# A change to a kernel

A Trainium2 kernel in raw Bass. Each change is traced through the code before it is run; then its result is given, and at the end why.

## The inputs

From the reference program:

~~~python
D_MODEL = 2048
BATCH = 1
SEQ = 256
DEPTH = 1
MIX_WIDTH = D_MODEL
RWKV_WIDTH = MIX_WIDTH // 2
RWKV_HEAD = 64
RWKV_HEADS = RWKV_WIDTH // RWKV_HEAD
DECAY_LORA = 64
AAA_LORA = 64
GATE_LORA = 160
RWKV_LN_EPS = 64e-5
ATT_WIDTH = MIX_WIDTH - RWKV_WIDTH
ATT_HEAD = 128
ATT_HEADS = ATT_WIDTH // ATT_HEAD
ATT_KV_HEADS = 2
IDX_HEADS = 16
IDX_HEAD = 64
TOPK_MAX = 256
Q_BLOCK = 128
ROPE_THETA = 500000.0
N_MEM = 256
CROSS_HEADS = 4
CROSS_HEAD = 128
D_FF = 4 * D_MODEL
NORM_EPS = 1e-5
RWKV_SPLITS = (RWKV_WIDTH, RWKV_WIDTH, RWKV_WIDTH, DECAY_LORA, AAA_LORA, GATE_LORA)
ATT_SPLITS = (ATT_WIDTH, ATT_KV_HEADS * ATT_HEAD, ATT_KV_HEADS * ATT_HEAD,
              IDX_HEADS * IDX_HEAD, IDX_HEAD, IDX_HEADS)
RWKV_COLS = sum(RWKV_SPLITS)
ATT_COLS = sum(ATT_SPLITS)
IN_COLS = RWKV_COLS + ATT_COLS
GRID_W = 64
CTX_LEN = 256
N_MIXERS = 3
N_MOD = 6
EPS = 1e-6
NEG_INF = -1e30
D_FF_2 = 5632
FFN_CONV = 3
CHUNK = 128
A_WIDTH = 2 * D_MODEL
A_GROUPS = 16
NA_HEADS = 16
def setup_inputs(seed=0):
    out = dict(first_inputs(seed))
    for name, value in second_inputs(seed + 1).items():
        if name != "x":
            out[name + "_2"] = value
    return out
def setup_inputs(seed=0):
    import zlib
    import numpy as np
    out = dict(_drawn_inputs(seed))
    spreads = {}
    factors = {'a0': 3.11,
     'k_k': 3.615,
     'lnx_w': 5.928,
     'lnx_b': 6.297,
     'norm_cross': 8.0,
     'norm_mem': 8.0,
     'norm_mlp': 7.546,
     'ffn_conv_b_2': 5.219}
    for name, (base, spread) in spreads.items():
        noise = np.random.default_rng([zlib.crc32(name.encode()), seed]).standard_normal(out[name].shape)
        drawn = base * np.exp(spread * noise) if base else spread * noise
        out[name] = jnp.asarray(drawn.astype(out[name].dtype))
    for name, factor in factors.items():
        out[name] = (out[name] * factor).astype(out[name].dtype)
    return out
~~~

## The kernel

This version passes the check below. Parts that the changes do not touch are left out, as marked.

~~~python
from contextlib import ExitStack
import numpy as np
import concourse.bass as bass
from concourse import mybir
F32 = mybir.dt.float32
F32R = mybir.dt.float32r
I32 = mybir.dt.int32
U8 = mybir.dt.uint8
ALU = mybir.AluOpType
ACT = mybir.ActivationFunctionType
AX_X = mybir.AxisListType.X
P = 128
T = 256
D = 2048
DC = D // P
# ... lines 16 to 29 left out
ADA_MLP = 128
# ... lines 31 to 41 left out
NPAR = _n
# ... lines 43 to 49 left out
class Steps:
    def __init__(self, sems, names):
        self.sems, self.names, self.next = sems, names.split(), [0] * len(sems)
    def wait(self, eng, g, i, name):
        eng.wait_ge(self.sems[g], len(self.names) * i + self.names.index(name) + 1)
    def done(self, ins, g, name):
        assert self.names[self.next[g]] == name, (self.names[self.next[g]], name)
        self.next[g] = (self.next[g] + 1) % len(self.names)
        ins.then_inc(self.sems[g], 1)
def make_mixers(nc, at, sem, A, K, e):
    proj, par, col, one, ps, ident, act_in = (e[x] for x in "proj par col one ps ident act_in".split())
# ... lines 61 to 78 left out
    W = 9 * K
    OP = OR + 36 * K
# ... lines 81 to 86 left out
    sg = temps("sg", [P, T], OT0 + 4 * K, 6 * K, OP + 4 * K, W)
# ... lines 88 to 162 left out
    def sync(sp):
        for g in lanes:
            sp.wait_ge(CD.sems[g], RWKV_ALL)
# ... lines 166 to 179 left out
    def gpsimd(pool):
        k = [0]
        def link(ins):
            ins.then_inc(tab_p, 1)
            k[0] += 1
            pool.wait_ge(tab_p, k[0])
# ... lines 186 to 192 left out
        pool.dma_start(posi[:, :], A["pos"].to_broadcast([P, T])).then_inc(pos_in, 16)
        pool.wait_ge(pos_in, 16)
        pool.wait_ge(e["par_in"], 16)
        pool.wait_ge(e["xn_ready"], 16)
# ... lines 197 to 250 left out
    def bank(i, g, what):
        return ps[:, BANKS[i > 0][what](g), :]
# ... lines 253 to 295 left out
    def scalar(act):
# ... lines 297 to 355 left out
        for g in lanes:
            act.wait_ge(CD.sems[g], RWKV_ALL)
# ... lines 358 to 377 left out
    def index_scalar(act, n):
# ... lines 379 to 392 left out
        if n == 70:
            ID.wait(act, 0, 0, "k0q")
            act.wait_ge(e["sh_done"], MIXED.index(T_K + 1) + 1)
# ... lines 396 to 415 left out
    def index_vector(dve, n):
        def d(name, ins, chain=False):
# ... lines 418 to 471 left out
        if n == 72:
            dve.wait_ge(mk_in, 32)
            dve.tensor_scalar(omka, col("k_a", 0, RWT), -1.0, 1.0, ALU.mult, ALU.add).then_inc(pre_d, 1)
# ... lines 475 to 485 left out
        if n == 88:
            dve.wait_ge(e["sh_done"], MIXED.index(T_R + 1) + 1)
            bonus_d(dve, 0)
        if n == 94:
            dve.wait_ge(e["sh_done"], MIXED.index(T_V + 1) + 1)
# ... lines 491 to 494 left out
        def jd(name, ins, chain=False):
# ... lines 496 to 590 left out
    def pd(dve, i, g, name, ins, chain=False):
# ... lines 592 to 600 left out
    def inverse_k_d(dve, i):
        for g in lanes:
            q = 2 * (i % 2) + g
            PA.wait(dve, g, i, "root")
# ... lines 605 to 611 left out
    def decay_sum_d(dve, i):
        for g in lanes:
            PA.wait(dve, g, i, "sg")
# ... lines 615 to 630 left out
            pd(dve, i, g, "at", dve.scalar_tensor_tensor(chunks(ar[q][:, 0, :]), chunks(kk[i][g][:, :]), -1.0, e1[q][:, :, 0:CH],
                                                    ALU.mult, ALU.mult))
# ... lines 633 to 643 left out
        def cd(i, g, name, ins, chain=False):
# ... lines 645 to 741 left out
        def hd_(name, ins, chain=False):
# ... lines 743 to 791 left out
    def spread(pe, out, x):
        for b in range(2):
            for hd in range(2):
                ins = pe.matmul(out[rows(hd), b * P:(b + 1) * P], x[:, 2 * b + hd:2 * b + hd + 1].to_broadcast([P, CH]), ident[:, :],
                         start=True, stop=True)
        return ins
    def spread_k_t(pe, i):
        for g in lanes:
            PD.wait(pe, g, i, "kv")
# ... lines 801 to 806 left out
    def turn_t(pe, i):
        for g in lanes:
# ... lines 809 to 817 left out
            for b in range(2):
                pe.transpose(bank(i, g, "tv")[:, b * P:(b + 1) * P], bk[q][:, 1, b * P:(b + 1) * P], ident[:, :])
                ins = pe.transpose(bank(i, g, "tv")[:, T + b * P:T + (b + 1) * P],
                                   tiles(2 * i + g)[2][:, b * P:(b + 1) * P], ident[:, :])
            PT.done(ins, g, "tr")
    def tensor(pe):
        mm = pe.matmul
        four = [(hd, b) for hd in range(2) for b in range(2)]
        def start(i):
# ... lines 827 to 854 left out
            for g in lanes:
                CD.wait(pe, g, i, "x0")
                for u, (hd, b) in enumerate(four):
# ... lines 858 to 861 left out
        def product(i, lv):
            for g in lanes:
# ... lines 864 to 866 left out
                for u, (hd, b) in enumerate(four):
# ... lines 868 to 882 left out
        def applied(i):
            for g in lanes:
                CD.wait(pe, g, i, "x5")
                CA.wait(pe, g, i, "zw")
                for u, (hd, b) in enumerate(four):
# ... lines 888 to 903 left out
            for g in lanes:
                for c in range(3):
                    o, b = rows(c % 2), c // 2
                    bank = 4 * g + (0 if c == 1 else 3)
                    n_at = (1, 1, 2)[c] * CH
                    for hd in range(2):
                        f = rows(hd)
                        if c:
                            mm(ps[f, bank, 0:CH], pa[g][o, hd, b, 0:CH], tm[i][g][o, 0, b, f], start=True, stop=True)
                        mm(ps[f, bank, n_at:n_at + CH], tm[i][g][o, 0, b, f], pa[g][o, hd, b, CH:P], start=True, stop=False)
                        ins = mm(ps[f, bank, n_at:n_at + CH], tm[i][g][o, 1, b, f], tm[i][g][o, 2, b, f], start=False, stop=True)
# ... lines 915 to 933 left out
        def tail(i):
# ... lines 935 to 943 left out
            for g in lanes:
                CD.wait(pe, g, i, "vi")
                CT.done(spread(pe, ps[:, 4 * g + 1, T:2 * T], rv[g][:, 4:8]), g, "vb")
# ... lines 947 to 956 left out
        def turned_p(k):
# ... lines 958 to 962 left out
            for b in range(3):
                ins = pe.transpose(ps[:, 4 * (k % 2) + 1, b * P:(b + 1) * P], sm[k % 4][:, b * P:(b + 1) * P], ident[:, :])
# ... lines 965 to 1013 left out
    return dict(sync=sync, gpsimd=gpsimd, scalar=scalar, vector=vector, tensor=tensor, loads=loads,
                late_loads=late_loads, lora_act=lora_act, index_scalar=index_scalar,
                index_vector=index_vector, index_tensor=index_tensor, lo=HD.sems[0], lo_all=len(HD.names))
def schedule(loop, iters, lens, split, evac, primed=False, ahead=None, aside=None, tail_first=False):
    S, R = sum(lens), RING + 1
    due, end = {}, 0
    for g, ln in enumerate(lens):
# ... lines 1021 to 1054 left out
def staged(t, *stages):
    for s, f in enumerate(stages):
# ... lines 1057 to 1063 left out
class Lin:
    def __init__(self, n0, g0, lens, iters):
        self.n0, self.g0, self.lens, self.iters, self.S = n0, g0, lens, iters, sum(lens)
# ... lines 1067 to 1070 left out
    def group(self, i, g):
        return self.g0 + i * len(self.lens) + g
    def tile(self, i, g, t):
        return 4 * self.group(i, g) + t
    def bank(self, g, t):
        return 4 * ((self.g0 + g) % 2) + t
def build(nc, A, out):
# ... lines 1078 to 1080 left out
    def sems(names):
        return [sem(x) for x in names.split()]
# ... lines 1083 to 1085 left out
    K = 1024
    def at(name, shape, off, dt=F32, end=None):
        size = 4
        for d in shape[1:]:
            size *= d
        assert off + size <= (room if end is None else end), (name, off, size)
        return nc.alloc_sbuf_tensor_at(name, shape, dt, offset=base + off)
    O_RAW, O_HI, O_LO, O_XN, O_ACT, O_P = 16 * K, 32 * K, 48 * K, 64 * K, 96 * K, 128 * K
    O_KV = O_P + (NT * TW * 4 + 31) // 32 * 32
    O_ADA = O_KV + 8 * K
    O_PAR = O_ADA + 8 * K
    O_TMP = O_PAR + (NPAR * 4 + 31) // 32 * 32
    h = at("h", [P, DC, T], 0)
# ... lines 1099 to 1101 left out
    xn = at("xn", [P, DC, 2 * T], O_XN, F32R)
    act_in = at("act_in", [P, DC, 2 * T], O_ACT, F32R)
    proj = at("proj", [P, NT, TW], O_P)
    kv = at("kv", [P, 8, T], O_KV)
    adaw = at("adaw", [P, 2, SLOT], O_ADA)
    par = at("par", [P, NPAR], O_PAR)
    hl = at("hl", [P, 4, T], O_TMP)
# ... lines 1109 to 1115 stand in the diff
    silu_c = at("silu_c", [P, DC], O_TMP + 11 * K + 512)
    zero = at("zero", [P, 1], O_TMP + 11 * K + 576)
    pick = at("pick", [P, 31], O_TMP + 11 * K + 608)
    ada = at("ada", [P, 16, 512], O_P)
    memx = at("memx", [P, DC, T], O_KV)
    sqm = at("sqm", [P, 4, T], O_P)
    ssm = at("ssm", [P, T], O_P + 4 * K)
    nx = at("nx", [P, 2, T], O_P + 5 * K)
# ... lines 1124 to 1129 left out
    sg = at("sg", [P, T], O_P + 36 * K)
    adaq = at("adaq", [P, 2, SLOT], O_KV)
    adb = at("adb", [P, 8, 512], O_P + 32 * K)
    ada_land = [adaw[:, 0, :], adaw[:, 1, :], adaq[:, 0, :], adaq[:, 1, :]]
    vtk = at("vtk", [P, AWC // 2, 2, T], O_P)
    vmix = at("vmix", [P, AWC, T], O_P)
    wst = at("wst", [P, 16, P], O_ACT + 24 * K)
    wsr = [at("wsr0", [P, 16, P], O_KV), at("wsr1", [P, 16, P], O_ADA)]
# ... lines 1138 to 1143 stand in the diff
    fin = at("fin", [P, DC, T], O_P + 16 * K)
    ps = ctx.enter_context(nc.psum_tensor("ps", [P, 8, 512], F32))
    def col(name, j=0, n=1):
        c = COL[name] + j
        return par[:, bass.ds(c, n)] if not isinstance(c, int) else par[:, c:c + n]
    def one(x):
        return x.rearrange("p a c -> p (a c)")
    L, n, g = {}, 0, 0
    for name, it, lens in [("w_in", 6, [8, 8]), ("mix_out", 1, [8] * 4), ("kv", 1, [8, 8]), ("q", 1, [8]),
                           ("o", 1, [2] * 4), ("mlp", 4, [8] * 8), ("a_v", 4, [8, 8]), ("a_uo", 2, [8] * 8),
                           ("ffn", 2, [8] * 12), ("ffn_tail", 1, [8] * 6 + [6] * 4)]:
        L[name] = Lin(n, g, lens, it)
# ... lines 1156 to 1159 left out
    AHEAD = {"mix_out": "kv", "kv": "q", "q": "o", "o": "mlp", "mlp": "a_v", "a_v": "a_uo", "a_uo": "ffn",
             "ffn": "ffn_tail"}
    TAIL_FIRST = ("q", "o", "mlp", "a_uo")
    w_landed = [sem(f"w_landed{r}") for r in range(RING)]
    x_in = [sem(f"x_in{q}") for q in range(4)]
    ada_landed = [sem(f"ada_landed{r}") for r in range(4)]
    hi_done, lo_done, slot_used, tile_done, hl_done, evac_done = sems(
        "hi_done lo_done slot_used tile_done hl_done evac_done")
    ada_sum, ada_red, row_done, mod_done = sems("ada_sum ada_red row_done mod_done")
# ... lines 1169 to 1175 stand in the diff
    mb_done, sh_done, omu_done = sems("mb_done sh_done omu_done")
    m_t, m_a, m_d = sems("m_t m_a m_d")
    y_done, y_sum, s_done, pads = sems("y_done y_sum s_done pads")
    NORM = {nm: k for k, nm in enumerate(["mix", "mem", "cross", "mlp", "final", "g0", "g1", "out"])}
    SQ, k = {}, 0
    for nm, c in [("mix", 16), ("mem", 16), ("cross", 16), ("mlp", 16), ("final", 32), ("g1", 16),
                  ("out", 16)]:
        SQ[nm] = (k, k + c)
        k += c
    XP = {nm: 16 * k for k, nm in enumerate(["mix", "mem", "cross", "mlp", "g0", "g1"])}
    HS = {"mix_out": (0, "cross"), "o": (16, "mlp"), "mlp": (32, "final"), "a_uo": (96, "g1"),
# ... lines 1187 to 1192 stand in the diff
    loaded = []
    def preload(act, func):
        k = len(loaded)
        loaded.append(func)
        act.activation(scr[:, k:k + 1], zero[:, :], func)
    def apart(eng):
        eng.nop(nofuse=True)
    mixer = make_mixers(nc, at, sem, A, K, dict(O_HI=O_HI, O_ACT=O_ACT, O_KV=O_KV, proj=proj, par=par,
                                                col=col, one=one, ps=ps, ident=ident, act_in=act_in,
# ... lines 1202 to 1212 stand in the diff
    FT = {"ffn": 0, "ffn_tail": 64}
    FC = {"ffn": 0, "ffn_tail": 32}
    def tile_wait(eng, lin, i, g, t):
        if t < 3:
            eng.wait_ge(tile_done, 3 * lin.group(i, g) + t + 1)
# ... lines 1218 to 1275 left out
    def cross_tensor(pe):
        for k in range(4):
            for b in range(2):
                ins = pe.matmul(ps[:, k, b * T:(b + 1) * T], qx[:, k, b * P:(b + 1) * P], kv[:, k, :], start=True, stop=True)
            XT.done(ins, 0, f"s{k}")
        def turned(k):
# ... lines 1282 to 1284 left out
            for b in range(2):
                for m in range(2):
                    ins = pe.transpose(ps[:, 4 + k % 2, (2 * m + b) * P:(2 * m + b + 1) * P], sx[:, k, b, m * P:(m + 1) * P],
                                       ident[:, :])
# ... lines 1289 to 1300 left out
    v_summed, v_root, v_scaled, w_scaled, mixed, shaped = sems("v_summed v_root v_scaled w_scaled mixed shaped")
    uo = L["a_uo"]
    MIX_AT = [(0, 4), (1, 3), (2, 3), (3, 3)]
    def mix_bank(k):
        return uo.bank(k + 1, 0)
# ... lines 1306 to 1314 left out
    def rstd_vector(dve):
        n = [0]
        def link(ins):
            ins.then_inc(v_summed, 1)
            n[0] += 1
            dve.wait_ge(v_summed, n[0])
        total, half_x, root, y, y2 = (avs[:, k, :] for k in range(5))
        dve.wait_ge(v_done, 16)
        link(dve.tensor_reduce(total, ssq[:, :, :], AX_X, ALU.add))
        link(dve.tensor_scalar(half_x, total, -0.5 / 4096, -0.5 * EPS_2, ALU.mult, ALU.add))
        dve.wait_ge(v_root, 1)
        link(dve.reciprocal(y, root))
        link(dve.tensor_tensor(y2, y, y, ALU.mult))
        link(dve.tensor_tensor(y2, y2, half_x, ALU.mult))
        link(dve.scalar_tensor_tensor(y, y2, 1.5, y, ALU.add, ALU.mult))
# ... lines 1330 to 1333 left out
    def shape(dve, k):
        for gr in range(4 * k, 4 * k + 4):
            dve.wait_ge(mixed, gr + 1)
            for q in range(2):
                dve.scalar_tensor_tensor(
                    vmix[:, 2 * gr + q, :].rearrange("p (n t) -> p n t", n=2),
                    ps[:, mix_bank(k) + gr % 4, q * T:(q + 1) * T].rearrange("p (n t) -> p n t", n=2),
                    col("g_v", 2 * gr + q), bsb[:, gr:gr + 1, :].to_broadcast([P, 2, P]), ALU.mult, ALU.add)\
                   .then_inc(shaped, 1)
    def mixing(pe, g, s):
# ... lines 1344 to 1347 left out
        k = MIX_AT.index((g, s))
        pe.wait_ge(w_scaled, k + 1)
        pe.wait_ge(v_scaled, k + 1)
        pe.wait_ge(evac_done, 8 + 4 * (uo.g0 + g))
# ... lines 1352 to 1359 left out
    def _(sp):
# ... lines 1361 to 1374 left out
        first = L["mix_out"].n0
# ... lines 1376 to 1389 left out
        mlp, a_v, uo = L["mlp"], L["a_v"], L["a_uo"]
        stream(first + 4, mlp.n0 + 4)
        stream_with_ada(mlp.n0, 0, ADA_MLP)
        stream(a_v.n0, a_v.n0 + 4)
        stream_with_ada(a_v.n0, ADA_MLP, ADA_V)
        stream(uo.n0, uo.n0 + 68)
        sp.wait_ge(mixed, 16)
        stream_with_ada(uo.n0 + 64, ADA_MLP + ADA_V, ADA_V)
        stream(L["ffn"].n0, NSLOT)
        for q in range(4):
            sp.wait_ge(fin_done, 4 * q + 4)
            sp.dma_start(out[:, 4 * q:4 * q + 4, :], fin[:, 4 * q:4 * q + 4, :]).then_inc(out_in, 16)
        sp.wait_ge(out_in, 64)
    @block.gpsimd
    def _(pool):
# ... lines 1405 to 1409 left out
        def sum_squares(nm, part=None):
            n0 = SQ[nm][0]
            if NORM[nm] > 0 and nm != "mem":
                pool.wait_ge(stat_done, 1 if nm == "cross" else NORM[nm])
            if nm == "mem":
                pool.wait_ge(stat_done, 1)
                pool.sem_inc(ss_done, 1)
            for m in range(*SQ[nm]) if part is None else part:
                q, two = m - n0, nm == "final"
                pool.wait_ge(sq_done, m + 1)
                if m:
                    pool.wait_ge(ss_done, m)
                acc, new, first = (ssm, sqm[:, q % 4, :], q == 0) if nm == "mem" else (ss, tt[:, q % 4, :], q == 0)
                if two:
                    acc, new, first = (sg, tg[:, q // 2 % 4, :], q == 1) if q % 2 else (ss, tt[:, q // 2 % 4, :], q == 0)
                if first:
                    pool.tensor_copy(acc[:, :], new).then_inc(ss_done, 1)
                else:
                    pool.tensor_tensor(acc[:, :], acc[:, :], new, ALU.add).then_inc(ss_done, 1)
        mixer["gpsimd"](pool)
        sum_squares("mem")
        sum_squares("cross")
        for nm in ("mlp", "final", "g1", "out"):
            sum_squares(nm)
    @block.scalar
    def _(act):
        act.dma_start(par[:, :], A["par"]).then_inc(par_in, 16)
        act.dma_start(ident[:, :], A["const"][:, C_ID, :]).then_inc(const_in, 16)
        act.dma_start(ones[:, :], A["const"][:, C_ONES, :]).then_inc(const_in, 16)
# ... lines 1439 to 1447 left out
        def half(lin, i, g, t):
            tile_wait(act, lin, i, g, t)
            act.wait_ge(evac_done, lin.tile(i, g, t) + 5)
            act.activation(hl[:, t, :], ps[:, lin.bank(g, t), T:2 * T], ACT.Copy).then_inc(hl_done, 1)
        def squares(src, dst, n0, chunks=range(DC)):
            for j in chunks:
                if j >= 4:
# ... lines 1455 to 1461 stand in the diff
        def prepare(nm, shift=None, chunks=range(DC)):
            dst, x = act_in if nm == "cross" else xn, sqm if nm == "mem" else tt
            for j in chunks:
                act.wait_ge(xp_done, XP[nm] + j + 1)
                b = zero[:, :] if shift is None else mod[:, shift + j:shift + j + 1]
                act.activation(dst[:, j, 0:T], x[:, j % 4, :], ACT.Identity, bias=b).then_inc(xh_done, 1)
        def residual(nm, i, down):
            def f(g):
                def q(t):
# ... lines 1471 to 1474 left out
                    act.activation(tt[:, t, :], h[:, j, :], ACT.Square).then_inc(sq_done, 1)
                    if nm == "mlp":
                        if j >= 4:
                            act.wait_ge(ss_done, SQ_AT[nm] + 2 * (j - 4) + 2)
                        act.activation(tg[:, t, :], h[:, j, :], ACT.Square, scale=col("norm_final", j)).then_inc(sq_done, 1)
                return q
            return f
        def high(nm, i, m):
            act.wait_ge(r_done, AI[nm] + 16 * i + m + 1)
            act.activation(act_in[:, m, 0:T], tt[:, m % 4, :], ACT.Copy).then_inc(ah_done, 1)
        def run(nm, evac, aside=None):
            lin = L[nm]
            schedule(unrolled if nm in ("w_in", "a_v", "a_uo") else loop, lin.iters, lin.lens, split(lin), lambda i, g, t: evac(lin, i, g, t),
                     nm == "w_in" or nm in AHEAD.values(), split(L[AHEAD[nm]]) if nm in AHEAD and nm != "q" else None, aside, nm in TAIL_FIRST)
        act.wait_ge(cols_zero, 2)
        for q in range(4):
            act.wait_ge(x_in[q], 16)
            squares(h, tt, 0, range(4 * q, 4 * q + 4))
        for p in range(RING):
            split(L["w_in"])(0, p)
        act.wait_ge(par_in, 16)
        act.wait_ge(cols_zero, 2)
        act.activation(silu_c[:, :], col("c", 0, DC), ACT.Silu).then_inc(silu_done, 1)
        norm("mix")
        prepare("mix")
        def w_in(lin, i, g, t):
            def before(t):
                j = 8 * i + 4 * g + t
                if j in MIXED:
                    c = MIXED.index(j)
# ... lines 1505 to 1507 left out
                    act.activation(tt[:, c % 4, :], proj[:, j, 0:T], ACT.Identity, bias=zero[:, :], scale=col("mu", mu_of(j)))\
                       .then_inc(mb_done, 1)
            staged(t, lambda t: half(lin, i, g, t), before)
        def index(i, p):
            n = 16 * i + p
            if n == 20:
                mixer["lora_act"](act)
            if n == 60:
                mixer["late_loads"](act)
            mixer["index_scalar"](act, n)
        run("w_in", w_in, index)
        mixer["scalar"](act)
        act.wait_ge(mixer["lo"], mixer["lo_all"])
        def mem_norm(i, p):
            if p < 9:
                squares(memx, sqm, SQ["mem"][0], range(4 * (p - 5), 4 * (p - 4)))
            if p == MEM_AT:
                norm("mem")
            if MEM_AT + 1 < p <= MEM_AT + 1 + DC:
                prepare("mem", None, [p - MEM_AT - 2])
        act.wait_ge(mem_in, 16)
        run("mix_out", lambda lin, i, g, t: staged(t, lambda t: half(lin, i, g, t), residual("mix_out", i, 0)(g)),
            mem_norm)
        def cross_norm(i, p):
            if p == CROSS_AT:
                norm("cross")
            if CROSS_AT + 1 < p <= CROSS_AT + 1 + DC // 2:
                prepare("cross", None, range(2 * (p - CROSS_AT - 2), 2 * (p - CROSS_AT - 1)))
        def values(lin, b):
# ... lines 1537 to 1542 left out
            act.activation(vx[:, :, b, :], ps[:, lin.bank(1, 2 * b), :].rearrange("p (a c) -> p a c", a=4), ACT.Copy)\
               .then_inc(evac_done, 2)
            act.sem_inc(hl_done, 2)
        run("kv", lambda lin, i, g, t: half(lin, i, g, t) if g == 0 else values(lin, t), cross_norm)
        run("q", half)
        cross_scalar(act, split(L["o"]))
        run("o", lambda lin, i, g, t: staged(t, lambda t: half(lin, i, g, t), residual("o", i, 0)(g)))
        norm("mlp")
        prepare("mlp")
        def mlp(lin, i, g, t):
            if g < 4:
                staged(t, lambda t: half(lin, i, g, t), lambda t: high("mlp", i, 4 * g + t))
            else:
                staged(t, lambda t: half(lin, i, g, t), residual("mlp", i, 4)(g))
        run("mlp", mlp)
        def rows(nm, sums, n):
            act.wait_ge(ada_red, 1 if nm == "g0" else 3)
            act.activation(sums[0:n, 0, :], ps[0:n, red_bank[nm], :], ACT.Copy).then_inc(row_done, 1)
        norm("final")
        norm("g0")
        rows("g0", ada, 16)
        act.wait_ge(mod_done, 1)
        act.dma_start(wst[:, :, :], A["wsT"]).then_inc(mix_in, 16)
        act.dma_start(bsb[:, :, :], A["bsb"]).then_inc(mix_in, 16)
        prepare("g0", 0)
        def a_v(lin, i, g, b):
# ... lines 1569 to 1576 left out
            act.activation(v, ps[:, lin.bank(g, 2 * b), :].rearrange("p (a c) -> p a c", a=2), ACT.Gelu_apprx_tanh)\
               .then_inc(evac_done, 2)
            act.wait_ge(evac_done, lin.tile(i, g, 2 * b + 1) + 9)
            act.activation(tt[:, 2 * b:2 * b + 2, :], v, ACT.Square, accum_out=ssq[:, b, o:o + 1]).then_inc(v_done, 1)
        run("a_v", a_v)
        act.sem_inc(hl_done, 32)
        rstd_scalar(act)
        def a_uo(lin, i, g, t):
            def gelu(t):
                act.wait_ge(evac_done, lin.tile(i, g, t) + 9)
                act.activation(tt[:, t, :], tt[:, t, :], ACT.Gelu_apprx_tanh).then_inc(g_done, 1)
# ... lines 1588 to 1591 left out
        run("a_uo", a_uo)
        norm("g1")
        rows("g1", adb, 8)
        prepare("g1", 48)
        def ffn(nm, up):
# ... lines 1597 to 1617 left out
        run("ffn", ffn("ffn", 8))
        run("ffn_tail", ffn("ffn_tail", 6))
        norm("out")
    @block.vector
    def _(dve):
# ... lines 1623 to 1628 stand in the diff
                r = p % RING
                n = lin.slot(i, p)
                dve.wait_ge(hi_done, n + 1)
                dve.tensor_tensor(wlo[:, r, :], raw[:, r, :], whi[:, r, :].bitcast(F32), ALU.subtract)\
                   .then_inc(lo_done, 1)
            return f
        def sum_ada(sums, n0, per=32):
            def f(i, p):
                if p % 2 == 0:
                    return
                m = (p - 5) // 2
                n, a = n0 + per * i + m, per // 8 * i + m // 8
                dve.wait_ge(ada_landed[m % 4], 4 * n0 + 4 * per * i + 16 * (m // 4) + 16)
                for c in range(2):
                    dst = sums[:, a, :] if isinstance(a, int) else one(sums[:, bass.ds(a, 1), :])
                    w = ada_land[m % 4][:, c * 512:(c + 1) * 512]
                    s = silu_c[:, 2 * (m % 8) + c:2 * (m % 8) + c + 1]
                    if m % 8 == 0 and c == 0:
                        ins = dve.tensor_scalar(dst, w, s, None, ALU.mult)
                    else:
                        dve.wait_ge(ada_sum, 2 * n + c + 7)
                        ins = dve.scalar_tensor_tensor(dst, w, s, dst, ALU.mult, ALU.add)
                    ins.then_inc(ada_sum, 1)
            return f
        def add(lin, i, g, t, dst):
            dve.wait_ge(hl_done, lin.tile(i, g, t) + 1)
            dve.tensor_tensor(dst, ps[:, lin.bank(g, t), 0:T], hl[:, t, :], ALU.add).then_inc(evac_done, 1)
        def norm(nm, eps, width=D):
            dve.wait_ge(stat_done, NORM[nm] + (2 if nm == "final" else 1))
# ... lines 1658 to 1683 stand in the diff
                dve.wait_ge(xh_done, XP[nm] + j + 1)
                s = zero[:, :] if shift is None else mod[:, shift + j:shift + j + 1]
# ... lines 1686 to 1697 stand in the diff
                   .then_inc(xp_done, 1)
                if j:
                    low(j - 1)
            if j == DC - 1:
                low(j)
        def residual(nm, i, down, gate=None):
            def f(g):
                def q(t):
                    m = 4 * (g - down) + t
                    if not sums_h(nm, i):
                        dve.wait_ge(ss_done, SQ_AT[nm])
                    elif nm == "mlp":
                        dve.wait_ge(ss_done, SQ_AT[nm] + max(0, 2 * (m - 4) + 2))
                    else:
                        dve.wait_ge(ss_done, SQ_AT[nm] + max(0, m - 3))
                    add(L[nm], i, g, t, tt[:, t, :])
                    dve.wait_ge(evac_done, L[nm].tile(i, g, t) + 9)
                    if gate is None:
                        ins = dve.tensor_tensor(h[:, m, :], h[:, m, :], tt[:, t, :], ALU.add)
                    else:
                        ins = dve.scalar_tensor_tensor(h[:, m, :], tt[:, t, :], mod[:, gate + m:gate + m + 1],
# ... lines 1719 to 1722 left out
        def low(nm, i, m):
            dve.wait_ge(ah_done, AI[nm] + 16 * i + m + 1)
            dve.tensor_tensor(act_in[:, m, T:2 * T], tt[:, m % 4, :], act_in[:, m, 0:T].bitcast(F32), ALU.subtract)\
               .then_inc(ai_ready, 1)
        def run(nm, evac, aside=None):
            lin = L[nm]
            schedule(unrolled if nm in ("w_in", "a_v", "a_uo") else loop, lin.iters, lin.lens, split(lin), lambda i, g, t: evac(lin, i, g, t),
                     nm == "w_in" or nm in AHEAD.values(), split(L[AHEAD[nm]]) if nm in AHEAD and nm != "q" else None, aside, nm in TAIL_FIRST)
# ... lines 1731 to 1733 left out
        for p in range(RING):
            split(L["w_in"])(0, p)
        norm("mix", EPS_1)
        prepare("mix", h, lambda j: col("norm_mix", j))
        dve.wait_ge(silu_done, 1)
        dve.wait_ge(cols_zero, 2)
        dve.tensor_scalar(col("omu", 0, 27), col("mu", 0, 27), -1.0, 1.0, ALU.mult, ALU.add).then_inc(omu_done, 1)
        dve.wait_ge(omu_done, 1)
        def w_in(lin, i, g, t):
            def mix(t):
                j = 8 * i + 4 * g + t
                if j in MIXED:
                    dve.wait_ge(mb_done, MIXED.index(j) + 1)
                    x = proj[:, j, 1:TW]
                    dve.scalar_tensor_tensor(x, x, col("omu", mu_of(j)), tt[:, MIXED.index(j) % 4, :], ALU.mult, ALU.add)\
                       .then_inc(sh_done, 1)
            staged(t, lambda t: add(lin, i, g, t, proj[:, 8 * i + 4 * g + t, 1:TW]), mix)
        run("w_in", w_in, lambda i, p: mixer["index_vector"](dve, 16 * i + p))
# ... lines 1752 to 1754 left out
        def mem_norm(i, p):
            if p == MEM_AT:
                norm("mem", EPS_1)
            if MEM_AT < p <= MEM_AT + DC:
                prepare("mem", memx, lambda j: col("norm_mem", j), None, [p - MEM_AT - 1])
        run("mix_out", lambda lin, i, g, t: residual("mix_out", i, 0)(g)(t), mem_norm)
        def cross_norm(i, p):
            if p == CROSS_AT:
                norm("cross", EPS_1)
            if CROSS_AT < p <= CROSS_AT + DC // 2:
                prepare("cross", h, lambda j: col("norm_cross", j), None,
                        range(2 * (p - CROSS_AT - 1), 2 * (p - CROSS_AT)))
        run("kv", lambda lin, i, g, t: add(lin, i, g, t, kv[:, t, :]) if g == 0 else None, cross_norm)
        run("q", lambda lin, i, g, t: add(lin, i, g, t, qx[:, t, :]))
        dve.wait_ge(evac_done, 8 + 4 * L["o"].g0)
        cross_vector(dve, split(L["o"]))
        run("o", lambda lin, i, g, t: residual("o", i, 0)(g)(t))
        norm("mlp", EPS_1)
        prepare("mlp", h, lambda j: col("norm_mlp", j))
        def mlp(lin, i, g, t):
            def up(t):
                m = 4 * g + t
                dve.wait_ge(ss_done, SQ_AT["mlp"])
                add(lin, i, g, t, tt[:, t, :])
                dve.wait_ge(evac_done, lin.tile(i, g, t) + 9)
                dve.scalar_tensor_tensor(tt[:, t, :], tt[:, t, :], 0.0, tt[:, t, :], ALU.max, ALU.mult)\
                   .then_inc(r_done, 1)
            if g < 4:
                staged(t, up, lambda t: low("mlp", i, 4 * g + t))
            else:
                residual("mlp", i, 4)(g)(t)
        run("mlp", mlp, sum_ada(ada, 0))
        norm("final", EPS_1)
        norm("g0", EPS_2)
        def modulation(q0, n, gain, nm):
# ... lines 1790 to 1796 stand in the diff
                                     ALU.add, ALU.mult).then_inc(mod_done, 1)
# ... lines 1798 to 1805 stand in the diff
                dve.wait_ge(ss_done, SQ_AT["a_uo"])
                add(lin, i, g, t, tt[:, t, :])
            def times_s(t):
                m = 4 * g + t
                dve.wait_ge(g_done, 16 * i + m + 1)
                dve.wait_ge(shaped, 16 * i + m + 1)
                v = vmix[:, 16 * i + m, :] if isinstance(i, int) else one(vmix[:, bass.ds(16 * i + m, 1), :])
                dve.tensor_tensor(tt[:, t, :], tt[:, t, :], v, ALU.mult).then_inc(r_done, 1)
# ... lines 1814 to 1817 left out
        def beside(i, p):
            if i == 1:
                sum_ada(adb, ADA_MLP)(i, p)
            for k, (g, s) in enumerate(MIX_AT):
                if (i, p) == (0, 8 * g + s + 4):
                    shape(dve, k)
        run("a_uo", a_uo, beside)
        norm("g1", EPS_2)
        dve.wait_ge(ada_red, 4)
        modulation(64, 32, 64, "g1")
        prepare("g1", h, lambda j: mod[:, 96 + DC + j:97 + DC + j], 48)
# ... lines 1829 to 1831 left out
        def ffn(nm, up):
            def f(lin, i, g, t):
# ... lines 1834 to 1848 left out
                def product(t):
                    if t >= 2:
                        m = 2 * g + t - 2
                        dve.wait_ge(ss_done, SQ_AT[nm])
                        dve.wait_ge(s_done, (2 * (len(lin.lens) - 4) * i + FT[nm] // 2) + 2 * g + t - 1)
                        dve.wait_ge(y_sum, 2 * (k4 + t) + 2)
                        dve.tensor_tensor(tt[:, m % 4, :], yc[:, t - 2, :], yc[:, t, :], ALU.mult).then_inc(r_done, 1)
                def lo(t):
                    if t >= 2:
                        low(nm, i, 2 * g + t - 2)
                staged(t, z, taps, product, lo)
            return f
        run("ffn", ffn("ffn", 8))
# ... lines 1862 to 1868 stand in the diff
        pe.sem_inc(slot_used, RING)
        def group(lin, i, g, x, ready, aside=None):
            p0 = lin.ends[g] - lin.lens[g]
            for s in range(lin.lens[g]):
                r = (p0 + s) % RING
# ... lines 1874 to 1876 left out
                for c in range(2):
# ... lines 1878 to 1881 left out
                    for t in range(4):
                        if first:
                            pe.wait_ge(evac_done, lin.tile(i, g, t) + 1)
                        b = lin.bank(g, t)
# ... lines 1886 to 1894 left out
        def group_by_token(lin, i, g, ready):
            p0 = lin.ends[g] - lin.lens[g]
            for s in range(lin.lens[g]):
                r = (p0 + s) % RING
                pe.wait_ge(lo_done, lin.slot(i, p0 + s) + 1 + RING)
                for c in range(2):
                    kc = 2 * s + c
                    first, last = kc == 0, kc == 2 * lin.lens[g] - 1
                    if ready:
                        pe.wait_ge(xn_ready, ready + kc + 1)
                    w = slice(c * 512, (c + 1) * 512)
                    for b in range(2):
                        if first:
                            pe.wait_ge(evac_done, lin.tile(i, g, 2 * b + 1) + 1)
                        out = ps[:, lin.bank(g, 2 * b), :]
# ... lines 1910 to 1916 left out
        def run(nm, x, ready, aside=None):
            lin = L[nm]
            def body(i, _):
                for g in range(len(lin.lens)):
                    xx, rd = (x(g), ready(i, g)) if callable(x) else (x, ready)
                    group(lin, i, g, xx, rd, aside)
            for i in range(lin.iters):
                body(i, i == lin.iters - 1)
        def stat(nm, after=None):
            b = stat_bank[nm]
# ... lines 1927 to 1939 stand in the diff
                group(lin, i, g, xn, (xn_ready, XP["mix"]) if i + g == 0 else None,
                      lambda g, s: mixer["index_tensor"](pe, 2 * i + g, s))
        mixer["tensor"](pe)
        pe.wait_ge(mixer["lo"], mixer["lo_all"])
        def mem_norm(g, s):
            if (g, s) == (1, 2):
                pe.wait_ge(evac_done, 8 + 4 * L["mix_out"].group(0, 1))
                stat("mem")
            if (g, s) == (2, 0):
                pe.wait_ge(rt_done, NORM["mem"] + 1)
        run("mix_out", act_in, None, mem_norm)
        def cross_norm(g, s):
            if (g, s) == (0, 5):
                stat("cross", L["kv"].group(0, 1))
        group(L["kv"], 0, 0, xn, (xn_ready, XP["mem"]), cross_norm)
        pe.wait_ge(rt_done, NORM["cross"] + 1)
        group_by_token(L["kv"], 0, 1, XP["mem"])
        run("q", act_in, (xn_ready, XP["cross"]))
        pe.wait_ge(evac_done, 8 + 4 * L["o"].g0)
        cross_tensor(pe)
# ... lines 1960 to 1965 stand in the diff
            b = red_bank[nm]
            pe.wait_ge(evac_done, 4 * after + 2)
            for a in part:
                pe.wait_ge(ada_sum, 7 + 2 * ((0 if nm == "g0" else ADA_MLP) + 8 * a + 8))
# ... lines 1970 to 1972 left out
        def turn_modulation(nm, sums, n):
            pe.wait_ge(row_done, 1 if nm == "g0" else 2)
            for t in range(4):
                ins = pe.transpose(ps[:, red_bank[nm], t * n:(t + 1) * n], sums[0:n, 0, t * P:(t + 1) * P], ident[0:n, 0:n])
# ... lines 1977 to 1985 stand in the diff
                group_by_token(lin, i, g, XP["g0"] if i + g == 0 else None)
        for i in range(uo.iters):
            for g in range(8):
                group(uo, i, g, xn if g < 4 else act_in, (ai_ready, AI["a_uo"] + 16 * i) if g == 4 else None,
                      (lambda g, s: mixing(pe, g, s)) if i == 0 else None)
        reduce_modulation("g1", L["ffn"].g0, adb, 8, range(4))
# ... lines 1992 to 2002 stand in the diff
def _slots(w, groups):
    rows = w.shape[0]
    outs = []
    for cols in groups:
# ... lines 2007 to 2014 left out
def _arrays(x):
    f = {k: np.asarray(v) for k, v in x.items()}
    w_in = f["w_in"][0]
# ... lines 2018 to 2023 left out
    s = _slots(w_in, groups)
# ... lines 2025 to 2051 left out
    put("norm_final", _chunks(f["norm_final"]))
    put("norm_g0", _chunks(f["norm_g_2"][0, 0]))
    put("norm_g1", _chunks(f["norm_g_2"][0, 1]))
    put("final_g", _chunks(f["final_g_2"]))
# ... lines 2056 to 2062 left out
    for q, (width, half) in enumerate(((128, 16), (64, 8))):
        inv = (np.float32(THETA) ** (-np.arange(half, dtype=np.float32) / np.float32(half))).astype(np.float32)
        p = np.arange(P) % width
# ... lines 2066 to 2097 left out
    feat = lambda v: np.ascontiguousarray(v.T.reshape(DC, P, T).transpose(1, 0, 2))
    return {
        "xT": feat(f["x"][0]), "memT": feat(f["mem"][0]), "pos": f["positions"].astype(np.int32), "stream": stream,
# ... lines 2101 to 2104 left out
def kernel(**inputs):
# ... lines 2106 to 2111 left out
    out = nc.dram_tensor("out", (P, DC, T), F32, kind="ExternalOutput").ap()
# ... lines 2113 to 2116 left out
~~~

## The check

Each version is built for the chip and then run in the instruction-level simulator with its race detector on. The run must end, and the outputs must be finite and agree with the reference within bounds. A version can fail by a data race, a semaphore race, a deadlock, NaN or inf, wrong values, a read of memory that it has not written, or a refusal by the build. The simulator fills memory that was never written with NaN and refuses most reads of bytes that still belong to an earlier tile.

## Change 1, to the kernel above

~~~diff
--- before.py
+++ after.py
@@ -1109,7 +1109,6 @@
     tt = at("tt", [P, 4, T], O_TMP + 4 * K)
     ss = at("ss", [P, T], O_TMP + 8 * K)
     rstd = at("rstd", [P, T], O_TMP + 9 * K)
-    half_x, root, rstd2 = hl[:, 0, :], hl[:, 1, :], hl[:, 2, :]
     ident = at("ident", [P, P], O_TMP + 10 * K)
     ones = at("ones", [P, P], O_TMP + 10 * K + 512)
     mod = at("mod", [P, 96 + 2 * DC], O_TMP + 11 * K)
@@ -1138,6 +1137,8 @@
     bsb = at("bsb", [P, 16, P], O_P + 40 * K, end=O_KV)
     ssq = at("ssq", [P, 2, 8], O_TMP + 11 * K + 736)
     scr = at("scr", [P, 16], O_TMP + 11 * K + 800)
+    nfg = at("nfg", [P, DC], O_TMP + 11 * K + 928)
+    nt = at("nt", [P, 8, 2], O_TMP + 11 * K + 864)
     avs = at("avs", [P, 8, 2], O_PAR + 4 * (COL["spare"]))
     zc = at("zc", [P, 4, T + 2], O_P)
     yc = at("yc", [P, 4, T], O_P + 8 * K)
@@ -1169,7 +1170,7 @@
     par_in, const_in, mem_in, mix_in, out_in = sems("par_in const_in mem_in mix_in out_in")
     sq_done, ss_done, stat_done, rt_done, rs_done, rstd_done = sems(
         "sq_done ss_done stat_done rt_done rs_done rstd_done")
-    rs2_done, xp_done, xh_done, xn_ready = sems("rs2_done xp_done xh_done xn_ready")
+    rs2_done, spread_done, xp_done, xh_done, xn_ready = sems("rs2_done spread_done xp_done xh_done xn_ready")
     h_sum, r_done, ah_done, ai_ready, g_done, v_done = sems("h_sum r_done ah_done ai_ready g_done v_done")
     cols_zero, silu_done, h_normed, fin_done = sems("cols_zero silu_done h_normed fin_done")
     x_t, x_a, x_d = sems("x_t x_a x_d")
@@ -1187,6 +1188,14 @@
           "ffn": (128, "out"), "ffn_tail": (160, "out")}
     SQ_AT = {"mix_out": SQ["cross"][0], "o": SQ["mlp"][0], "mlp": SQ["final"][0], "a_uo": SQ["g1"][0],
              "ffn": SQ["out"][0], "ffn_tail": SQ["out"][0]}
+    stat_bank = {nm: L[ph].bank(0, 0) for nm, ph in [("mix", "w_in"),
+                                                     ("mlp", "mlp"), ("final", "a_v"), ("g0", "a_v"),
+                                                     ("g1", "ffn")]}
+    stat_bank["mem"], stat_bank["cross"] = L["mix_out"].bank(0, 1), L["kv"].bank(1, 0)
+    stat_bank["out"] = L["ffn_tail"].bank(10, 0)
+    SPREADS = ["mix", "mlp", "g0", "g1", "out"]
+    spread_bank = {nm: 4 - 4 * (stat_bank[nm] // 4) + 1 for nm in SPREADS}
+    RS = {}
     def sums_h(nm, i):
         return nm != "ffn" and isinstance(i, int) and i == L[nm].iters - 1
     AI = {"mlp": 0, "a_uo": 64, "ffn": 96, "ffn_tail": 128}
@@ -1202,11 +1211,6 @@
                                                 evac_done=evac_done, apart=apart, preload=preload, memx=memx, mem_in=mem_in, par_in=par_in,
                                                 O_HL=O_TMP, O_RAW=O_RAW, O_ADA=O_ADA, xn_ready=xn_ready, sh_done=sh_done,
                                                 p_done=8 + 4 * 12))
-    stat_bank = {nm: L[ph].bank(0, 0) for nm, ph in [("mix", "w_in"),
-                                                     ("mlp", "mlp"), ("final", "a_v"), ("g0", "a_v"),
-                                                     ("g1", "ffn")]}
-    stat_bank["mem"], stat_bank["cross"] = L["mix_out"].bank(0, 1), L["kv"].bank(1, 0)
-    stat_bank["out"] = L["ffn_tail"].bank(10, 0)
     norm_after = {"mlp": L["mlp"].g0, "final": L["a_v"].g0,
                   "g0": L["a_v"].g0, "g1": L["ffn"].g0, "out": L["ffn_tail"].g0 + 10}
     red_bank = {"g0": stat_bank["final"] + 1, "g1": stat_bank["g1"] + 1}
@@ -1455,7 +1459,7 @@
                     act.wait_ge(ss_done, n0 + j - 3)
                 act.activation(dst[:, j % 4, :], src[:, j, :], ACT.Square).then_inc(sq_done, 1)
         def norm(nm):
-            y, x = (nx[:, 1, :], nx[:, 0, :]) if nm in ("mem", "cross") else (root, half_x)
+            y, x = (nx[:, 1, :], nx[:, 0, :]) if nm in ("mem", "cross") else (nt[:, 1, :], nt[:, 0, :])
             preload(act, ACT.Sqrt)
             act.wait_ge(rt_done, NORM[nm] + 1)
             act.activation(y, x, ACT.Sqrt, scale=-2.0).then_inc(rs_done, 1)
@@ -1623,6 +1627,7 @@
         dve.sem_inc(lo_done, RING)
         dve.sem_inc(evac_done, 8)
         dve.sem_inc(ada_sum, 7)
+        links = [0]
         loop = looped(dve)
         def split(lin):
             def f(i, p):
@@ -1658,26 +1663,32 @@
             b = stat_bank[nm]
             if nm in norm_after:
                 dve.wait_ge(evac_done, 8 + 4 * norm_after[nm])
-            m = [4 * NORM[nm] + (nm not in ("mix", "mem", "cross", "mlp", "final"))]
-            y = rstd[:, :] if nm != "g0" else rstd2
-            half_x, root = (nx[:, 0, :], nx[:, 1, :]) if nm in ("mem", "cross") else (hl[:, 0, :], hl[:, 1, :])
+            wide = nm in ("mem", "cross")
+            half_x, root, y, sq = ((nx[:, 0, :], nx[:, 1, :], rstd[:, :], nx[:, 1, :]) if wide else
+                                   (nt[:, 0, :], nt[:, 1, :], nt[:, 4 if nm == "final" else 2, :], nt[:, 3, :]))
             def link(ins):
                 ins.then_inc(rstd_done, 1)
-                m[0] += 1
-                dve.wait_ge(rstd_done, m[0])
+                links[0] += 1
+                dve.wait_ge(rstd_done, links[0])
             if nm == "g0":
-                m[0] -= 1
-                link(dve.tensor_tensor(root, rstd[:, :], rstd[:, :], ALU.mult))
-                dve.tensor_tensor(half_x, ps[:, b, T:2 * T], root, ALU.mult).then_inc(rs2_done, 1)
+                link(dve.tensor_tensor(sq, nt[:, 4, :], nt[:, 4, :], ALU.mult))
+                dve.tensor_tensor(half_x, ps[:, b, 2:4], sq, ALU.mult).then_inc(rs2_done, 1)
                 dve.wait_ge(rs2_done, 1)
                 dve.tensor_scalar(half_x, half_x, -0.5 / width, -0.5 * eps, ALU.mult, ALU.add).then_inc(rt_done, 1)
             else:
-                dve.tensor_scalar(half_x, ps[:, b, 0:T], -0.5 / width, -0.5 * eps, ALU.mult, ALU.add).then_inc(rt_done, 1)
+                x = ps[:, b:b + 2, 0] if nm == "mix" else ps[:, b, 0:T if wide else 2]
+                dve.tensor_scalar(half_x, x, -0.5 / width, -0.5 * eps, ALU.mult, ALU.add)\
+                   .then_inc(rt_done, 1)
             dve.wait_ge(rs_done, NORM[nm] + 1)
             link(dve.reciprocal(y, root))
-            link(dve.tensor_tensor(root, y, y, ALU.mult))
-            link(dve.tensor_tensor(root, root, half_x, ALU.mult))
-            link(dve.scalar_tensor_tensor(y, root, 1.5, y, ALU.add, ALU.mult))
+            link(dve.tensor_tensor(sq, y, y, ALU.mult))
+            link(dve.tensor_tensor(sq, sq, half_x, ALU.mult))
+            link(dve.scalar_tensor_tensor(y, sq, 1.5, y, ALU.add, ALU.mult))
+            if nm == "g0":
+                link(dve.tensor_tensor(nt[:, 2, :], y, nt[:, 4, :], ALU.mult))
+            RS[nm] = links[0]
+        def scale_of(nm):
+            return ps[:, spread_bank[nm], 0:T]
         def prepare(nm, src, gain, shift=None, chunks=range(DC)):
             dst, x = act_in if nm == "cross" else xn, sqm if nm == "mem" else tt
             def low(j):
@@ -1686,12 +1697,12 @@
                 dve.scalar_tensor_tensor(dst[:, j, T:2 * T], x[:, j % 4, :], s, dst[:, j, 0:T].bitcast(F32),
                                          ALU.add, ALU.subtract).then_inc(xn_ready, 1)
             for j in chunks:
-                r = rstd[:, :]
-                if nm == "g0":
-                    dve.scalar_tensor_tensor(h[:, j, :], h[:, j, :], col("norm_final", j), rstd[:, :], ALU.mult, ALU.mult)\
-                       .then_inc(h_normed, 1)
-                    dve.wait_ge(h_normed, j + 1)
-                    r = rstd2
+                r = rstd[:, :] if nm in ("mem", "cross") else scale_of(nm)
+                if j == 0 and nm in SPREADS:
+                    dve.wait_ge(spread_done, SPREADS.index(nm) + 1)
+                if nm == "g0" and j == 4:
+                    dve.tensor_copy(rstd[:, :], ps[:, spread_bank[nm], T:2 * T]).then_inc(h_normed, 1)
+                    dve.wait_ge(h_normed, 1)
                 if j >= 4:
                     dve.wait_ge(xn_ready, XP[nm] + j - 3)
                 dve.scalar_tensor_tensor(x[:, j % 4, :], src[:, j, :], gain(j), r, ALU.mult, ALU.mult)\
@@ -1790,7 +1801,7 @@
             dve.tensor_tensor(mod[:, q0:q0 + n].rearrange("p (a t) -> p a t", t=4),
                               ps[:, red_bank[nm], 0:n].rearrange("p (t a) -> p a t", t=4),
                               col("ada_b", q0, n).rearrange("p (a t) -> p a t", t=4), ALU.add).then_inc(mod_done, 1)
-            k = 1 if nm == "g0" else 3
+            k = 1 if nm == "g0" else 4
             dve.wait_ge(mod_done, k)
             dst = 96 if nm == "g0" else 96 + DC
             dve.scalar_tensor_tensor(mod[:, dst:dst + DC], mod[:, gain:gain + DC], 1.0, col("norm_" + nm, 0, DC),
@@ -1798,8 +1809,17 @@
             dve.wait_ge(mod_done, k + 1)
         dve.wait_ge(ada_red, 2)
         modulation(0, 64, 16, "g0")
-        prepare("g0", h, lambda j: mod[:, 96 + j:97 + j], 0)
-        run("a_v", lambda lin, i, g, t: None, sum_ada(adb, ADA_MLP, 8))
+        dve.tensor_tensor(nfg[:, :], mod[:, 96:96 + DC], col("norm_final", 0, DC), ALU.mult).then_inc(mod_done, 1)
+        dve.wait_ge(mod_done, 3)
+        prepare("g0", h, lambda j: nfg[:, j:j + 1], 0)
+        def final_norm(i, p):
+            if p % 2 == 0 and i < 2:
+                j = 8 * i + (p - 6) // 2
+                dve.scalar_tensor_tensor(h[:, j, :], h[:, j, :], col("norm_final", j), rstd[:, :], ALU.mult, ALU.mult)\
+                   .then_inc(h_normed, 1)
+            sum_ada(adb, ADA_MLP, 8)(i, p)
+        run("a_v", lambda lin, i, g, t: None, final_norm)
+        dve.wait_ge(h_normed, 1 + DC)
         rstd_vector(dve)
         def a_uo(lin, i, g, t):
             def u(t):
@@ -1862,7 +1882,9 @@
         run("ffn_tail", ffn("ffn_tail", 6))
         norm("out", EPS_2)
         for j in range(DC):
-            dve.scalar_tensor_tensor(fin[:, j, :], h[:, j, :], col("final_g", j), rstd[:, :], ALU.mult, ALU.mult)\
+            if j == 0:
+                dve.wait_ge(spread_done, SPREADS.index("out") + 1)
+            dve.scalar_tensor_tensor(fin[:, j, :], h[:, j, :], col("final_g", j), scale_of("out"), ALU.mult, ALU.mult)\
                .then_inc(fin_done, 1)
     @block.tensor
     def _(pe):
@@ -1927,13 +1949,31 @@
             pe.wait_ge(ss_done, SQ[nm][1])
             if after is not None:
                 pe.wait_ge(evac_done, 4 * after + 1)
-            pe.matmul(ps[:, b, 0:T], ones[:, :], (ssm if nm == "mem" else ss)[:, :], start=True, stop=True).then_inc(stat_done, 1)
+            if nm in ("mem", "cross"):
+                pe.matmul(ps[:, b, 0:T], ones[:, :], (ssm if nm == "mem" else ss)[:, :], start=True, stop=True)\
+                  .then_inc(stat_done, 1)
+                return
+            for k, x in enumerate((ss, sg) if nm == "final" else (ss,)):
+                for c in range(2):
+                    ins = pe.matmul(ps[:, b, 2 * k + c:2 * k + c + 1], x[:, c * P:(c + 1) * P], ones[:, 0:1], start=True, stop=True)
+                ins.then_inc(stat_done, 1)
+        def spread(nm):
+            b = spread_bank[nm]
+            pe.wait_ge(rstd_done, RS[nm])
+            for k in (2, 4) if nm == "g0" else (2,):
+                for c in range(2):
+                    o = T * (k == 4) + c * P
+                    ins = pe.matmul(ps[:, b, o:o + P], nt[:, k, c:c + 1].to_broadcast([P, P]), ident[:, :], start=True, stop=True)
+            ins.then_inc(spread_done, 1)
         pe.wait_ge(const_in, 32)
         pe.wait_ge(cols_zero, 5)
         for j in range(DC):
             pe.wait_ge(sq_done, j + 1)
-            pe.matmul(ps[:, stat_bank["mix"], 0:T], ones[:, :], tt[:, j % 4, :], start=j == 0, stop=j == DC - 1)\
-              .then_inc(stat_done if j == DC - 1 else ss_done, 1)
+            for c in range(2):
+                ins = pe.matmul(ps[:, stat_bank["mix"] + c, 0:1], tt[:, j % 4, c * P:(c + 1) * P], ones[:, 0:1],
+                                start=j == 0, stop=j == DC - 1)
+            ins.then_inc(stat_done if j == DC - 1 else ss_done, 1)
+        spread("mix")
         lin = L["w_in"]
         for i in range(lin.iters):
             for g in range(2):
@@ -1960,6 +2000,7 @@
         XD.wait(pe, 0, 0, "lo3")
         run("o", act_in, None)
         stat("mlp", L["mlp"].g0)
+        spread("mlp")
         run("mlp", lambda g: xn if g < 4 else act_in,
             lambda i, g: {0: (xn_ready, XP["mlp"]), 4: (ai_ready, AI["mlp"] + 16 * i)}.get(g))
         def reduce_modulation(nm, after, sums, n, part):
@@ -1977,9 +2018,9 @@
             ins.then_inc(ada_red, 1)
         reduce_modulation("g0", L["a_v"].g0, ada, 16, range(5))
         stat("final", L["a_v"].g0)
-        pe.matmul(ps[:, stat_bank["final"], T:2 * T], ones[:, :], sg[:, :], start=True, stop=True).then_inc(stat_done, 1)
         reduce_modulation("g0", L["a_v"].g0, ada, 16, range(5, 16))
         turn_modulation("g0", ada, 16)
+        spread("g0")
         lin = L["a_v"]
         for i in range(lin.iters):
             for g in range(2):
@@ -1992,11 +2033,13 @@
         stat("g1", L["ffn"].g0)
         reduce_modulation("g1", L["ffn"].g0, adb, 8, range(4, 8))
         turn_modulation("g1", adb, 8)
+        spread("g1")
         run("ffn", lambda g: xn if g < 8 else act_in,
             lambda i, g: {0: (xn_ready, XP["g1"]), 8: (ai_ready, AI["ffn"] + 16 * i)}.get(g))
         run("ffn_tail", lambda g: xn if g < 6 else act_in,
             lambda i, g: {6: (ai_ready, AI["ffn_tail"])}.get(g))
         stat("out", L["ffn_tail"].g0 + 10)
+        spread("out")
     ctx.close()
 def _chunks(v):
     return np.asarray(v, np.float32).reshape(-1, P).T
~~~

### Trace

1. Hunks in order:
- The `half_x, root, rstd2` aliases on `hl` go.
- `nfg` (O_TMP+11K+928) and `nt` (O_TMP+11K+864) appear.
- `spread_done` is new.
- `stat_bank` moves up; `SPREADS`, `spread_bank` and `RS` are added.
- ACT `norm` uses `nt`.
- DVE `norm` works on [P,2] columns and counts with `links`.
- `prepare` reads its scale from PSUM and copies to `rstd` at g0, j=4.
- `modulation` has k=4 for g1; `nfg` is built.
- Scaling of `h` moves into `final_norm` beside a_v.
- The `fin` loop reads PSUM.
- PE `stat` emits columns, and `spread` is called for mix, mlp, g0, g1, out.

2. Space. `scr` is 64 bytes at 800..864, `nt` is 8*2*4=64 at 864..928, `nfg` is 64 at 928..992. `ssq` ends at 800 and `pick` at 732, so nothing overlaps. The top of this region grows by 128 bytes. `room` and NPAR are in omitted lines, so the total cannot be formed.

3. Values of `stat`. `matmul(out[:,col], x[:, c*P:(c+1)*P], ones[:,0:1])` gives out[m]=sum over p of x[p, cP+m]: tokens land on partitions. For mix, c=0 accumulates in bank 0 column 0 and c=1 in bank 1 column 0, from `start=j==0` to `stop=j==15`. Could one start clear the other's written bits? They sit in different banks, and the Trainium skill's PSUM page limits the clearing to one bank. DVE reads `ps[:, b:b+2, 0]`, matching. The other norms put single-matmul groups in one bank at columns 0,1 (final also 2,3). A later start clears bits, never data, and nothing accumulates there.

4. Values of `spread`. The stationary operand is `nt[:,k,c:c+1]` broadcast to [P,P], and the moving operand is `ident`: out[m,n]=nt[n,k,c]. Both c halves fill 0:T; for g0, k=4 fills T:2T. The result is the row scale on all partitions. `ident` and `ones` are loaded before `pe.wait_ge(const_in, 32)` passes.

5. Count of `rstd_done`. Links in order: mix 4, mem 8, cross 12, mlp 16, final 20; g0 adds one, four and one, reaching 26; g1 30, out 34. For the five norms in `SPREADS`, `RS` holds 4, 16, 26, 30, 34. The vector block fills it in source order before the tensor block reads it. Each RS wait therefore covers the last write of `nt[:,2,:]`.

6. Count of `stat_done`. mix 1, mem 2, cross 3, mlp 4, final 5 and 6 (one per k), g1 7, out 8. DVE final waits 4+2=6, g0 waits 6, g1 7, out 8. The removed separate `sg` matmul is replaced by k=1. Pool's g1 sums wait 6, after both reads of `ss` and `sg`.

7. Banks of the mix spread: stat bank 0, spread bank 5. Who writes bank 5 while DVE still reads it? w_in group 0 uses 0..3; group 1 uses 4..7. PE reaches group 1 after kc=15 of group 0, which waits for xn_ready 16. `low(15)` raises that after every read of `scale_of`. The `index_tensor` work beside group 0 is omitted and cannot be judged.

8. Banks of the rest. Group bases: mlp 23, a_v 55, a_uo 63, ffn 79, tail group 10 is 113; all odd, so stat bank 4 and spread bank 1. The last prior group (22, 54, 78, 112) used banks 0..3. DVE `norm` waits `evac_done` 8+4*base, covering that group, and PE follows through RS. Later, mlp group 1 and ffn group 1 write bank 1 only after group 0 saw all 16 `xn_ready`. a_v uses banks 4,6 and 0,2, never 1, while DVE reads bank 1. Bank 5 (`red_bank`) is separate. No collision follows.

9. Reuse of `nt`. ACT reads `nt[:,0,:]` and writes `nt[:,1,:]` between `rt_done` and `rs_done`, both waited. Could norm g0 overwrite `nt[:,2,:]` while PE still reads it for mlp? DVE waited `spread_done` 2 in prepare mlp first. For g1 the wait of 3 came first, for out the wait of 4. The final norm keeps its y in row 4, which g0 leaves alone; rows 0,1,3 are rewritten after links. The DRAIN warning about same-engine read after write is met by the link waits.

10. g0 arithmetic. half_x = sum((h*nf)^2)*y4^2 scaled, then y2, then y2*y4 in row 2. `nfg` = mod[96+j]*norm_final. h*nfg*(y2*y4) equals the old two-step product. `scale_of` is the only PSUM tensor input of its instruction, within the VectorE limit of one.

11. `mod_done`: modulation g0 gives 1 and 2, `nfg` makes 3 and is waited. g1 gives 4, waited with k=4, then 5. ACT waits 1, then `xp_done` per chunk. This agrees.

12. `final_norm`. For a_v, S=16, and the printed `squares` calls at p=5..8 with `(p-5)` show p running 5..20. Even p gives j=0..7 at i=0 and 8..15 at i=1: p=6 is 0, p=20 at i=1 is 15. All sixteen chunks are scaled once. `rstd` was copied at j=4 of prepare g0 and `h_normed` 1 was waited. prepare reads all of `h` earlier, and each read's `xp_done` is waited by ACT, whose `xh_done` DVE waits for in `low(j)`. The new wait `1 + DC` = 17 is met exactly before a_uo updates `h`. Odd p still runs `sum_ada` with m=0..7.

13. Waiting cycles. g0: PE does stat, the reduction, the transpose (needs ACT's row, which needs DVE's norm), then spread, which needs RS 26. DVE finishes its norm, waits `ada_red` 2, modulates, then waits `spread_done` 3. No edge turns back. g1 has the same shape with `ada_red` 4. mix, mlp and out need only norm, then spread, then use.

14. mem and cross keep T-wide forms: `sq` is `nx[:,1,:]`, the old root, and y is `rstd`. The g0 copy into `rstd` comes long after cross used it.

15. Forecast: no fault stands. The riskiest access is DVE reading its scale from bank 5 or 1 during prepare; it is closed by the per-chunk `xn_ready` waits of group 0 before PE reaches that bank. The residual doubt is the omitted `room`, NPAR and `index_tensor` lines.

Verdict before the run: it passes the check (chance of passing: 84 in 100).

### Result

The version passed the check.

## Why change 1 passed

A near version failed with a data race:

~~~text
RaceCondition: Single-core race (core 0)
WRITE(nt_92) without proper synchronization with prior op WRITE(scr_90) which is Activation instruction #662, but this WRITE is only synchronized with Activation instructions through #661.
Prior Instruction I-2915 : ACT Activation out=[dt.float32@scr_90_set+9:[[16, 128], [1, 1]]] in=[dt.float32@zero_67_set:[[1, 128], [1, 1]], 0, 1, 0] func=ActivationFunctionType.Sqrt 
[cut]
~~~

From that version to this one:

~~~diff
--- before.py
+++ after.py
@@ -1138,6 +1138,6 @@
     ssq = at("ssq", [P, 2, 8], O_TMP + 11 * K + 736)
     scr = at("scr", [P, 16], O_TMP + 11 * K + 800)
-    nfg = at("nfg", [P, DC], O_TMP + 11 * K + 896)
-    nt = at("nt", [P, 8, 2], O_TMP + 11 * K + 832)
+    nfg = at("nfg", [P, DC], O_TMP + 11 * K + 928)
+    nt = at("nt", [P, 8, 2], O_TMP + 11 * K + 864)
     avs = at("avs", [P, 8, 2], O_PAR + 4 * (COL["spare"]))
     zc = at("zc", [P, 4, T + 2], O_P)
~~~

The easiest place to break is the space between two small tiles. `preload` writes `scr[:, k:k + 1]` on ACT, and in ACT `norm` it is issued before `act.wait_ge(rt_done, NORM[nm] + 1)`. Nothing in that norm orders it against DVE's write of `nt[:, 0, :]`. The two engines are therefore safe only if the bytes differ.

In this version they do: `scr` is 16*4=64 bytes from offset 800, so it ends at 864. `nt = at("nt", [P, 8, 2], O_TMP + 11 * K + 864)` starts there and ends at 928, where `nfg` starts.

The near version put `nt` at 832. The message names `scr_90_set+9`, which is bytes 836 to 840, and that is `nt[:, 0, 1]` there, half of `half_x`. The later write of `nt_92` was synchronized with ACT only through #661, while the preload is #662. The message as cut does not name the writer of `nt_92`; likely it is DVE's `half_x` write.

The rule on unordered writes comes from the message; the overlap comes from the offsets. On a chip a late preload could replace `half_x` with sqrt(0)=0 (not run). The builder's `at` asserts only the upper bound, so it let the overlap through.

The trace in hindsight. The forecast was right. Step 2 decided it: 800..864, 864..928 and 928..992 recount correctly, and with them the near version's overlap is closed. It did not say why the gap matters, namely that the `scr` preload runs before the `rt_done` wait, and step 15 named the spread banks as riskiest instead.

Step 3 is false in "The other norms put single-matmul groups in one bank at columns 0,1": mem and cross still write `0:T`, as step 14 says.

The link counts 4 to 34, `stat_done` 8, group bases 23, 55, 63, 79 and 113, and `1 + DC` = 17 recount correctly. Step 7 left `index_tensor` open, step 2 left `room` and NPAR open, and step 12 inferred where p starts; the pass settles these for the build and simulator.

To carry over. When small tiles are placed at hand-written offsets, add up each neighbour's end in bytes, and check which engine writes the neighbour with no wait between, such as a dummy activation issued before its norm's wait.
